# A change to a kernel

A Trainium2 kernel in raw Bass for eight cores. Each change is traced through the code before it is run; then its result is given, and at the end why.

## The inputs

From the reference program:

~~~python
D_MODEL = 1024
BATCH = 4
SEQ = 4096
DEPTH = 1
CHUNK = 64
N_META = 16
Q_BLOCK = 128
D_CONV = 512
CONV_WIDTH = 31
N_HEADS = 8
QK_NOPE = 64
QK_ROPE = 32
V_HEAD = 64
D_ATTN = N_HEADS * V_HEAD
Q_LORA = 384
KV_LORA = 256
ROPE_THETA = 10000.0
D_MIX = D_CONV + D_ATTN
D_IN = 2 * D_CONV + Q_LORA + KV_LORA + QK_ROPE
D_FF = 2816
FFN_CONV_WIDTH = 3
EPS = 1e-6
NEG = -1e30
def setup_inputs(seed: int = 0) -> dict:
    key = jax.random.key(seed)
    ks = jax.random.split(key, 24)
    f32 = jnp.float32
    def nrm(k, shape, scale):
        return jax.random.normal(k, shape, f32) * scale
    def gain(k, shape):
        return 1.0 + 0.02 * jax.random.normal(k, shape, f32)
    L = DEPTH
    return {
        'x': jax.random.normal(ks[0], (BATCH, SEQ, D_MODEL), f32),
        'meta_tokens': nrm(ks[1], (N_META, D_MODEL), 1.0),
        'mix_norm_g': gain(ks[2], (L, D_MODEL)),
        'w_in': nrm(ks[3], (L, D_MODEL, D_IN), D_MODEL ** -0.5),
        'q_norm_g': gain(ks[4], (L, Q_LORA)),
        'w_uq': nrm(ks[5], (L, Q_LORA, N_HEADS * (QK_NOPE + QK_ROPE)), Q_LORA ** -0.5),
        'kv_norm_g': gain(ks[6], (L, KV_LORA)),
        'w_ukv': nrm(ks[7], (L, KV_LORA, N_HEADS * (QK_NOPE + V_HEAD)), KV_LORA ** -0.5),
        'conv_w': nrm(ks[8], (L, CONV_WIDTH, D_CONV), CONV_WIDTH ** -0.5),
        'conv_b': nrm(ks[9], (L, D_CONV), 0.02),
        'conv_ln_g': gain(ks[10], (L, D_CONV)),
        'conv_ln_b': nrm(ks[11], (L, D_CONV), 0.02),
        'conv_out_g': gain(ks[12], (L, D_CONV)),
        'attn_out_g': gain(ks[13], (L, D_ATTN)),
        'w_out': nrm(ks[14], (L, D_MIX, D_MODEL), D_MIX ** -0.5),
        'ffn_norm_g': gain(ks[15], (L, D_MODEL)),
        'w_ffn_up': nrm(ks[16], (L, D_MODEL, 2 * D_FF), D_MODEL ** -0.5),
        'ffn_conv_w': nrm(ks[17], (L, FFN_CONV_WIDTH, 2 * D_FF), FFN_CONV_WIDTH ** -0.5),
        'ffn_conv_b': nrm(ks[18], (L, 2 * D_FF), 0.02),
        'w_ffn_down': nrm(ks[19], (L, D_FF, D_MODEL), D_FF ** -0.5),
        'final_norm_g': gain(ks[20], (D_MODEL,)),
    }
~~~

## The kernel

This version passes the check below. Parts that the changes do not touch are left out, as marked.

~~~python
import numpy as np
import ml_dtypes
from contextlib import ExitStack
import concourse.bass as bass
import concourse.mybir as mybir
from concourse.bass_utils import run_bass_kernel_spmd
F32 = mybir.dt.float32
BF = mybir.dt.bfloat16
AF = mybir.ActivationFunctionType
ALU = mybir.AluOpType
D = 1024
NWIN = 2080
HALO = 32
NOWN = 2048
NPRE = 2048
NMETA = 16
NK = NPRE + NMETA + NOWN
KOWN = NPRE + NMETA
EPS = 1e-6
SCALE = 96 ** -0.5
NEGM = -30000.0
UPAD = 30
V_GOUT = 0
V_CW = 8
V_CB = V_CW + 124
V_LG = V_CB + 4
V_LB = V_LG + 4
V_FW = V_LB + 4
V_FB = V_FW + 132
NV = V_FB + 44
FFN_MACROS = [[(32, 510), (542, 173)], [(715, 510), (1225, 173)], [(1398, 510), (1908, 172)]]
class Arena:
    def __init__(self, nc, lo=16512, hi=229344):
        self.nc = nc
        self.lo = lo
        self.hi = hi
        self.n = 0
    def _size(self, shape, dt):
        n = 1
        for x in shape[1:]:
            n *= x
        b = n * (2 if dt == BF else 4)
        return (b + 31) // 32 * 32
    def up(self, name, shape, dt=F32):
        sz = self._size(shape, dt)
        off = self.lo
        self.lo += sz
        assert self.lo <= self.hi, ("SBUF overflow", name, self.lo, self.hi)
        self.n += 1
        return self.nc.alloc_sbuf_tensor_at("%s_%d" % (name, self.n), list(shape), dt, offset=off)
    def down(self, name, shape, dt=F32):
        sz = self._size(shape, dt)
        self.hi -= sz
        assert self.lo <= self.hi, ("SBUF overflow", name, self.lo, self.hi)
        self.n += 1
        return self.nc.alloc_sbuf_tensor_at("%s_%d" % (name, self.n), list(shape), dt, offset=self.hi)
def blocks_of(n, bs=128):
    return [(r, min(bs, n - r)) for r in range(0, n, bs)]
def build():
    nc = bass.Bass("TRN2", target_bir_lowering=False)
    es = ExitStack()
    def dram(name, shape, dt=F32, out=False):
        return nc.dram_tensor(name, list(shape), dt, kind="ExternalOutput" if out else "ExternalInput")
    xw_d = dram("xw", [NWIN, D])
    xp_d = dram("xp", [NPRE, D])
    meta_d = dram("meta", [NMETA, D])
    csk_d = dram("csk", [128, 33, 32])
    csq_d = dram("csq", [128, 17, 32])
# ... lines 69 to 72 left out
    vecs_d = dram("vecs", [128, NV])
    gin_d = dram("gin", [128, D])
    gq_d = dram("gq", [128, 384])
    gkv_d = dram("gkv", [128, 256])
    gffn_d = dram("gffn", [128, D])
    gfin_d = dram("gfin", [128, D])
    win_d = dram("win", [128, 8, 1696])
# ... lines 80 to 86 left out
    A = Arena(nc)
    ident = A.up("ident", [128, 128], BF)
    onesm = A.up("onesm", [128, 128], BF)
    onecol = A.up("onecol", [128, 1], BF)
    onesf = A.up("onesf", [128, 64], F32)
    vecs = A.up("vecs", [128, NV])
    swT = A.up("swT", [128, 4, NWIN], BF)
    stat1 = A.up("stat1", [128, 34 * 3])
    statu = A.up("statu", [128, 50 * 3])
    statc = A.up("statc", [128, 18 * 6])
    statf = A.up("statf", [128, 18 * 3])
    statd = A.up("statd", [128, 18 * 3])
    ps = es.enter_context(nc.psum_tensor("ps", [128, 8, 512], F32))
    psb = ps.bitcast(BF)
    mark_persist = A.lo
    ckvnT = A.up("ckvnT", [128, 2, NK], BF)
    krotT = A.up("krotT", [32, NK], BF)
    cqnT = A.up("cqnT", [128, 3, NWIN], BF)
    wuq = A.up("wuq", [128, 3, 768], BF)
    wk = A.up("wk", [128, 2, 512], BF)
    wv = A.up("wv", [128, 2, 512], BF)
    mark_lat = A.lo
    diag = A.up("diag", [128, 4, 31, 128], BF)
    uT = A.up("uT", [128, 4, UPAD + NWIN], BF)
    mark1 = A.lo
    win = A.up("win", [128, 8, 1696], BF)
    gin = A.up("gin", [128, D])
    gq = A.up("gq", [128, 384])
    gkv = A.up("gkv", [128, 256])
    csk = A.up("csk", [128, 33, 32])
    csq = A.up("csq", [128, 17, 32])
    xts = [A.up("xt%d" % i, [128, D]) for i in range(3)]
    junk = A.up("junk", [128, D], BF)
    junku = A.up("junku", [128, 384], BF)
    nbs = [A.up("nb%d" % i, [128, D], BF) for i in range(2)]
    nTs = [A.up("nT%d" % i, [128, 8, 512], BF) for i in range(3)]
# ... lines 123 to 127 left out
    A.lo = mark1
# ... lines 129 to 133 left out
    A.lo = mark_lat
    wout = A.down("wout", [128, 8, D], BF)
    oT = A.down("oT", [128, 4, NWIN], BF)
    QT = A.up("QT", [128, 8, NWIN], BF)
# ... lines 138 to 146 left out
    A.lo = mark_persist
# ... lines 148 to 161 left out
    def sem(name):
        return es.enter_context(nc.semaphore(name))
    B1 = []
    for g in range(4):
        for bi, (r0, nb) in enumerate(blocks_of(512)):
# ... lines 167 to 170 left out
        for bi, (r0, nb) in enumerate(blocks_of(512)):
            B1.append((xw_d, HALO + g * 512 + r0, nb, r0, 6 + g, KOWN + g * 512 + r0, HALO + g * 512 + r0,
                       17 + g * 4 + bi, 1 + g * 4 + bi))
    NB1 = len(B1)
# ... lines 175 to 183 left out
    NU1 = len(U1)
    kv_order = [n for n, u in enumerate(U1) if u[1] == "kv"]
    q_order = [n for n, u in enumerate(U1) if u[1] == "q"]
    def units_of(b):
        return [n for n in (kv_at.get(b), q_at.get(b)) if n is not None]
    group_last = {}
    for b, blk in enumerate(B1):
        group_last[blk[4]] = b
    GL = []
    for g in range(5, 10):
        wcol = 0 if g == 5 else HALO + (g - 6) * 512
        ntok = HALO if g == 5 else 512
        for i in range(4):
            GL.append((g, i, wcol, ntok, group_last[g] + 5 + i))
    STEPS1 = max(NB1 + 9, GL[-1][4] + 2)
    s_ident = sem("ident_loaded")
    s_vecs = sem("vecs_loaded")
    s_mem = sem("pool_memsets")
    s_win = sem("win_loaded")
    s_w3 = sem("proj_weights_loaded")
    s_gains = sem("gains_loaded")
    s_x = [sem("x_loaded%d" % i) for i in range(3)]
    s_upad = sem("upad_zeroed")
    s_diag = sem("diag_built")
    s_xsq = sem("x_squared")
    s_xrt = sem("x_root")
    s_xrc = sem("x_rstd")
    s_nb = sem("x_normed")
    s_ptr = sem("x_transposed")
    s_nT = sem("nT_copied")
    s_plat = sem("lat_product")
    s_usq = sem("lat_squared")
    s_urt = sem("lat_root")
    s_urc = sem("lat_rstd")
    s_rope = sem("krot_parts")
    s_lat = sem("lat_normed")
    s_pltr = sem("lat_transposed")
    s_latT = sem("latT_copied")
    s_pglu = sem("glu_product")
    s_sig = sem("glu_sigmoid")
    s_glu = sem("glu_done")
    END1 = [(s_nT, NB1), (s_latT, NU1), (s_lat, NU1), (s_glu, 20), (s_diag, 124), (s_pltr, NU1), (s_pglu, 20), (s_nb, NB1)]
    C2 = [(0, HALO)] + [(HALO + g * 512, 512) for g in range(4)]
    s_pcv = sem("conv_product")
    s_y = sem("conv_biased")
    s_ybf = sem("conv_bf16")
    s_ysq = sem("conv_squared")
    s_pmean = sem("ln_mean")
    s_psq = sem("ln_meansq")
    s_mean = sem("ln_mean_copied")
    s_m2a = sem("ln_mean_squared")
# ... lines 235 to 258 left out
    def add_keys(h):
        for (c0, n) in key_tiles:
            U3.append(("K", h, c0, n))
# ... lines 262 to 296 left out
    NG, NE = len(gidx), len(eidx)
# ... lines 298 to 307 left out
    BL, UP, DN = [], [], []
# ... lines 309 to 320 left out
    NBL = [len(bl) for bl in BL]
# ... lines 322 to 345 left out
    s_pdn = sem("down_product")
    s_dadd = sem("down_added")
    s_dsq = sem("down_squared")
    s_drt = sem("down_root")
    s_drc = sem("down_rstd")
    s_dout = sem("down_out")
    s_out = sem("out_stored")
    NOUT = blo[3]
    def sp_program(e):
        e.dma_start(ident[:], ident_d.ap()).then_inc(s_ident, 16)
        e.dma_start(vecs[:], vecs_d.ap()).then_inc(s_vecs, 16)
        e.dma_start(gin[:], gin_d.ap()).then_inc(s_gains, 16)
        e.dma_start(gq[:], gq_d.ap()).then_inc(s_gains, 16)
        e.dma_start(gkv[:], gkv_d.ap()).then_inc(s_gains, 16)
        e.dma_start(csk[:], csk_d.ap()).then_inc(s_gains, 16)
        e.dma_start(csq[:], csq_d.ap()).then_inc(s_gains, 16)
        for b, (src, row, nb, r0, g, kcol, wcol, ck, cq) in enumerate(B1):
            if b >= 3:
                e.wait_ge(s_nb, b - 2)
            e.dma_start(xts[b % 3][:nb], src.ap()[row:row + nb, :]).then_inc(s_x[b % 3], 16)
        for (s, v) in END1 + END2:
            e.wait_ge(s, v)
        e.dma_start(csq3[:], csq4_d.ap()).then_inc(s_csq3, 16)
        for h in range(8):
            e.dma_start(QT[96:105, h, :], maskq_d.ap()).then_inc(s_msk, 16)
        for i in range(2):
            e.dma_start(KTs[i][96:105, :], maskk_d.ap()).then_inc(s_msk, 16)
            e.dma_start(KTs[i][64:96, :], krotT[:, :]).then_inc(s_msk, 16)
        for n in range(16):
            if n >= 2:
                e.wait_ge(s_wout, n - 1)
            kc, hf = n // 2, n % 2
            e.dma_start(wstage[n % 2][:], wout_d.ap()[:, kc, hf * 512:(hf + 1) * 512]).then_inc(s_wst[n % 2], 16)
        for (s, v) in END3:
            e.wait_ge(s, v)
        e.dma_start(gfin[:], gfin_d.ap()).then_inc(s_gains5, 16)
        e.dma_start(gffn[:], gffn_d.ap()).then_inc(s_gains5, 16)
        for mi in range(3):
            for k, (_, s, tok0, nb, col, hs) in enumerate(BL[mi]):
                n = blo[mi] + k
                if n >= 2:
                    e.wait_ge(s_h, 4 * (n - 1))
                e.dma_start(xt5[n % 2][:nb], xw_d.ap()[tok0:tok0 + nb, :]).then_inc(s_x5[n % 2], 16)
            for k, (_, s, tok0, nb, col, hs) in enumerate(BL[mi]):
                n = blo[mi] + k
                lo = max(tok0, s)
                e.wait_ge(s_dout, n + 1)
                e.dma_start(out_d.ap()[lo - HALO:tok0 + nb - HALO, :], outs[lo - tok0:nb, :]).then_inc(s_out, 16)
        e.wait_ge(s_out, 16 * NOUT)
    def pool_program(e):
        e.memset(onesm[:], 1.0 / 512.0).then_inc(s_mem, 1)
        e.memset(onecol[:], 1.0).then_inc(s_mem, 1)
        e.memset(onesf[:], 1.0).then_inc(s_mem, 1)
        for kc in range(8):
            e.dma_start(win[:, kc, :], win_d.ap()[:, kc, :], max_dma_last_dim=8192).then_inc(s_win, 16)
        for kc in range(3):
            e.dma_start(wuq[:, kc, :], wuq_d.ap()[:, kc, :], max_dma_last_dim=8192).then_inc(s_w3, 16)
        for kc in range(2):
            e.dma_start(wk[:, kc, :], wk_d.ap()[:, kc, :], max_dma_last_dim=8192).then_inc(s_w3, 16)
            e.dma_start(wv[:, kc, :], wv_d.ap()[:, kc, :], max_dma_last_dim=8192).then_inc(s_w3, 16)
        for (s, v) in END1 + END2:
            e.wait_ge(s, v)
        e.memset(rden[:], 0.0).then_inc(s_mem3, 1)
        e.memset(Vt[:, :, :, 64:65], 1.0).then_inc(s_mem3, 1)
        for (s, v) in END3:
            e.wait_ge(s, v)
        e.memset(actT[:], 0.0).then_inc(s_actz, 1)
        for mi in range(3):
            for k, (_, s, tok0, nb, col, hs) in enumerate(BL[mi]):
                n = blo[mi] + k
                if n >= 1:
                    e.wait_ge(s_pst, 2 * n)
                e.tensor_tensor(sqs[0][:, :, 0:nb], swT[:, :, tok0:tok0 + nb], swT[:, :, tok0:tok0 + nb], ALU.mult).then_inc(s_sq5, 1)
                e.tensor_tensor(sqs[1][:, :, 0:nb], oT[:, :, tok0:tok0 + nb], oT[:, :, tok0:tok0 + nb], ALU.mult).then_inc(s_sq5, 1)
            for j in range(22):
                w = mi * 22 + j
                if w >= 2:
                    e.wait_ge(s_pup, 2 * (w - 1))
                e.dma_start(wups[w % 2][:], wup_d.ap()[j], max_dma_last_dim=8192).then_inc(s_wup[w % 2], 16)
                if mi == 0:
                    e.dma_start(wdn[:, j, :], wdn_d.ap()[:, j, :], max_dma_last_dim=8192).then_inc(s_wdn, 16)
    def pe_stage1(e):
        e.wait_ge(s_ident, 16)
        glu_at = {gl[4]: m for m, gl in enumerate(GL)}
        for t in range(STEPS1):
            b = t - 7
            if 0 <= b < NB1:
                nb = B1[b][2]
                for n in units_of(b):
                    _, kind, k = U1[n]
                    tb = 2 + n % 2
                    e.wait_ge(s_lat, n + 1)
                    if n >= 2:
                        e.wait_ge(s_latT, n - 1)
                    if kind == "kv":
                        e.transpose(psb[:, tb, 0:nb], latkv[k % 2][:nb, 0:128], ident[:nb, :nb])
                        e.transpose(psb[:, tb, 128:128 + nb], latkv[k % 2][:nb, 128:256], ident[:nb, :nb])
                        e.transpose(psb[0:32, tb, 256:256 + nb], krot_sb[k % 2][:nb, 0:32], ident[:nb, :nb]).then_inc(s_pltr, 1)
                    else:
                        e.transpose(psb[:, tb, 0:nb], latq[k % 2][:nb, 0:128], ident[:nb, :nb])
                        e.transpose(psb[:, tb, 128:128 + nb], latq[k % 2][:nb, 128:256], ident[:nb, :nb])
                        e.transpose(psb[:, tb, 256:256 + nb], latq[k % 2][:nb, 256:384], ident[:nb, :nb]).then_inc(s_pltr, 1)
            if t in glu_at:
                m = glu_at[t]
                g, i, wcol, ntok, _ = GL[m]
                nT = nTs[g % 3]
                e.wait_ge(s_nT, group_last[g] + 1)
                if m >= 1:
                    e.wait_ge(s_glu, m)
                for kc in range(8):
                    e.matmul(ps[:, 6, 0:ntok], win[:, kc, i * 128:(i + 1) * 128], nT[:, kc, 0:ntok], start=(kc == 0), stop=(kc == 7))
                for kc in range(8):
                    mm = e.matmul(ps[:, 7, 0:ntok], win[:, kc, 512 + i * 128:512 + (i + 1) * 128], nT[:, kc, 0:ntok], start=(kc == 0), stop=(kc == 7))
                mm.then_inc(s_pglu, 1)
            b = t - 5
            if 0 <= b < NB1:
                nb, r0, g = B1[b][2], B1[b][3], B1[b][4]
                nT = nTs[g % 3]
                if b == 0:
                    e.wait_ge(s_win, 128)
                e.wait_ge(s_nT, b + 1)
                for n in units_of(b):
                    _, kind, k = U1[n]
                    bank = 4 + n % 2
                    if n >= 2:
                        e.wait_ge(s_lat, n - 1)
                    lo, w = (1408, 288) if kind == "kv" else (1024, 384)
                    for kc in range(8):
                        mm = e.matmul(ps[:nb, bank, 0:w], nT[:, kc, r0:r0 + nb], win[:, kc, lo:lo + w], start=(kc == 0), stop=(kc == 7))
                    mm.then_inc(s_plat, 1)
            b = t - 3
            if 0 <= b < NB1:
                nb = B1[b][2]
                e.wait_ge(s_nb, b + 1)
                if b >= 2:
                    e.wait_ge(s_nT, b - 1)
                for kc in range(8):
                    mm = e.transpose(psb[:, b % 2, kc * 128:kc * 128 + nb], nbs[b % 2][:nb, kc * 128:(kc + 1) * 128], ident[:nb, :nb])
                mm.then_inc(s_ptr, 1)
    def pe_stage2(e):
        for (s, v) in END1:
            e.wait_ge(s, v)
        e.wait_ge(s_mem, 3)
        for ti, (c0, n) in enumerate(C2):
            for i in range(4):
                k = ti * 4 + i
# ... lines 492 to 648 left out
        for k, (_, s, tok0, nb, col, hs) in enumerate(bl):
# ... lines 650 to 659 left out
    def pe_program(e):
        pe_stage1(e)
        pe_stage2(e)
        pe_stage3a(e)
        pe_stage3b(e)
        for mi in range(3):
            pe_stage5(e, mi)
    def act_stage1(e):
        glu_at = {gl[4] + 1: m for m, gl in enumerate(GL)}
        for t in range(STEPS1):
            b = t - 8
            if 0 <= b < NB1:
                nb, kcol, wcol = B1[b][2], B1[b][5], B1[b][6]
                for n in units_of(b):
                    tb = 2 + n % 2
                    e.wait_ge(s_pltr, n + 1)
                    if U1[n][1] == "kv":
                        src = psb[:, tb, 0:256].rearrange("p (k t) -> p k t", k=2)[:, :, 0:nb]
                        e.activation(ckvnT[:, :, kcol:kcol + nb], src, AF.Copy)
                        e.activation(krotT[0:32, kcol:kcol + nb], psb[0:32, tb, 256:256 + nb], AF.Copy).then_inc(s_latT, 1)
                    else:
                        src = psb[:, tb, 0:384].rearrange("p (k t) -> p k t", k=3)[:, :, 0:nb]
                        e.activation(cqnT[:, :, wcol:wcol + nb], src, AF.Copy).then_inc(s_latT, 1)
            if t in glu_at:
                m = glu_at[t]
                ntok = GL[m][3]
                e.wait_ge(s_pglu, m + 1)
                if m >= 2:
                    e.wait_ge(s_glu, m - 1)
                e.activation(sig_sb[m % 2][:, 0:ntok], ps[:, 7, 0:ntok], AF.Sigmoid).then_inc(s_sig, 1)
            b = t - 6
            if 0 <= b < NB1:
                nb = B1[b][2]
                for n in units_of(b):
                    w = 256 if U1[n][1] == "kv" else 384
                    e.wait_ge(s_plat, n + 1)
                    e.activation(junku[:nb, 0:w], ps[:nb, 4 + n % 2, 0:w], AF.Square, accum_out=statu[:nb, 3 * n + 0:3 * n + 1]).then_inc(s_usq, 1)
                    e.wait_ge(s_usq, n + 1)
                    e.activation(statu[:nb, 3 * n + 1:3 * n + 2], statu[:nb, 3 * n + 0:3 * n + 1], AF.Sqrt, bias=EPS, scale=1.0 / w).then_inc(s_urt, 1)
            b = t - 4
            if 0 <= b < NB1:
                nb, r0, g = B1[b][2], B1[b][3], B1[b][4]
                e.wait_ge(s_ptr, b + 1)
                if g >= 3 and r0 == 0:
                    e.wait_ge(s_plat, units_of(group_last[g - 3])[-1] + 1)
                    if g - 3 >= 5:
                        e.wait_ge(s_pglu, 4 * (g - 3 - 5) + 4)
                src = psb[:, b % 2, :].rearrange("p (k t) -> p k t", k=8)[:, :, 0:nb]
                e.activation(nTs[g % 3][:, :, r0:r0 + nb], src, AF.Copy).then_inc(s_nT, 1)
            b = t - 2
            if 0 <= b < NB1:
                nb = B1[b][2]
                e.wait_ge(s_xsq, b + 1)
                e.activation(stat1[:nb, 3 * b + 1:3 * b + 2], stat1[:nb, 3 * b + 0:3 * b + 1], AF.Sqrt, bias=EPS, scale=1.0 / D).then_inc(s_xrt, 1)
            b = t - 1
            if 0 <= b < NB1:
                nb = B1[b][2]
                e.wait_ge(s_x[b % 3], 16 * (b // 3 + 1))
                e.activation(junk[:nb], xts[b % 3][:nb], AF.Square, accum_out=stat1[:nb, 3 * b + 0:3 * b + 1]).then_inc(s_xsq, 1)
    def act_stage2(e):
        for (s, v) in END1:
            e.wait_ge(s, v)
        e.wait_ge(s_vecs, 16)
        for ti, (c0, n) in enumerate(C2):
            for i in range(4):
                k = ti * 4 + i
                e.wait_ge(s_pcv, k + 1)
                if ti >= 1:
                    e.wait_ge(s_t1, 4 * (ti - 1) + i + 1)
                    e.wait_ge(s_psq, ti)
                e.activation(y_sb[:, i, 0:n], ps[:, k % 4, 0:n], AF.Identity, bias=vecs[:, V_CB + i:V_CB + i + 1]).then_inc(s_y, 1)
                e.wait_ge(s_y, k + 1)
                e.activation(ysq[:, i, 0:n], y_sb[:, i, 0:n], AF.Square).then_inc(s_ysq, 1)
            e.wait_ge(s_pmean, ti + 1)
            if ti >= 1:
                e.wait_ge(s_t2, 4 * ti)
            e.activation(stat[:, 0, 0:n], ps[:, 4, 0:n], AF.Copy).then_inc(s_mean, 1)
            e.activation(stat[:, 1, 0:n], ps[:, 4, 0:n], AF.Square).then_inc(s_m2a, 1)
            e.wait_ge(s_var, 2 * ti + 2)
            e.activation(stat[:, 1, 0:n], stat[:, 1, 0:n], AF.Sqrt).then_inc(s_sq2, 1)
            for i in range(4):
                k = ti * 4 + i
                e.wait_ge(s_t2, k + 1)
                e.activation(swT[:, i, c0:c0 + n], tmp2[k % 2][:, 0:n], AF.Silu, bias=vecs[:, V_LB + i:V_LB + i + 1],
                             scale=vecs[:, V_LG + i:V_LG + i + 1]).then_inc(s_sw, 1)
    def act_stage3a(e):
        for (s, v) in END2:
            e.wait_ge(s, v)
        e.wait_ge(s_mem3, 2)
        for bi, (c0, nk) in enumerate(key_blocks):
            e.wait_ge(s_pv0, bi + 1)
            src = ps[:nk, 6 + bi % 2, :].rearrange("p (h d) -> p h d", h=8)
            e.activation(Vt[:nk, bi, :, 0:64], src, AF.Copy).then_inc(s_v, 1)
        for t in range(17 + 3):
            bi = t - 3
            if bi >= 0:
                c0, nb = win_blocks[bi]
                e.wait_ge(s_pqt, bi + 1)
                src = psb[0:96, 4 + bi % 2, :].rearrange("p (h t) -> p h t", h=8)[:, :, 0:nb]
                e.activation(QT[0:96, :, c0:c0 + nb], src, AF.Copy).then_inc(s_qt, 1)
            bi = t - 1
            if 0 <= bi < 17:
                c0, nb = win_blocks[bi]
                for half in range(2):
# ... lines 764 to 767 left out
                    dst = qbf[bi % 2][:nb, half * 384:(half + 1) * 384].rearrange("p (h d) -> p h d", h=4)
                    e.activation(dst[:, :, 0:64], src[:, :, 0:64], AF.Copy).then_inc(s_qn, 1)
    def act_stage3b(e):
        for u, un in enumerate(U3):
            if un[0] != "G":
                continue
            _, h, qc, nq, grp, first, last = un
            g = gidx[u]
            gs, nk, qo = len(grp), grp[0][1], grp[0][4]
            b0 = 2 * (slot[u] % 3)
            e.wait_ge(s_qk, g + 1)
            if g >= 2:
                e.wait_ge(s_pv, g - 1)
            e.activation(PTs[g % 2][:nk, 0:gs, qo:nq], ps[:nk, b0:b0 + gs, qo:nq], AF.Exp, scale=SCALE).then_inc(s_exp, 1)
    def act_stage5(e, mi):
        bl = BL[mi]
# ... lines 784 to 787 left out
        for t in range(len(bl) + 7):
            k = t - 7
            if 0 <= k < len(bl):
# ... lines 791 to 795 left out
                src = psb[:, 4 + k % 2, :].rearrange("p (k t) -> p k t", k=8)[:, :, 0:nb]
                e.activation(nT2[:, :, col:col + nb], src, AF.Copy).then_inc(s_nT2, 1)
            k = t - 5
            if 0 <= k < len(bl):
                n = n0 + k
                nb, hs = bl[k][3], bl[k][5]
                e.wait_ge(s_h, 4 * n + 4)
                e.activation(junk5[:nb], h1[:nb, hs, :], AF.Square, accum_out=statf[:nb, 3 * n + 0:3 * n + 1]).then_inc(s_hsq, 1)
                e.wait_ge(s_hsq, n + 1)
                e.activation(statf[:nb, 3 * n + 1:3 * n + 2], statf[:nb, 3 * n + 0:3 * n + 1], AF.Sqrt, bias=EPS, scale=1.0 / D).then_inc(s_hrt, 1)
            k = t - 2
            if 0 <= k < len(bl):
                n = n0 + k
                nb = bl[k][3]
                for z in range(2):
                    e.wait_ge(s_pst, 2 * n + z + 1)
                    e.activation(statc[:nb, 6 * n + 3 * z:6 * n + 3 * z + 1], ps[:nb, 6 + z, 0:1], AF.Copy).then_inc(s_cst, 1)
                    e.wait_ge(s_cst, 2 * n + z + 1)
                    e.activation(statc[:nb, 6 * n + 3 * z + 1:6 * n + 3 * z + 2], statc[:nb, 6 * n + 3 * z:6 * n + 3 * z + 1], AF.Sqrt, bias=EPS, scale=1.0 / 512).then_inc(s_crt, 1)
        NU = len(UP[mi])
        for t in range(NU + 2):
# ... lines 817 to 825 left out
            if k < NU:
# ... lines 827 to 831 left out
                for z in range(2):
                    cc = j + 22 * z
                    e.activation(accs[2 * (uq % 2) + z][:, 0:n], ps[:, 2 * (k % 3) + z, 2:n + 2], AF.Identity,
                                 bias=vecs[:, V_FB + cc:V_FB + cc + 1], scale=vecs[:, V_FW + cc * 3 + 2:V_FW + cc * 3 + 3]).then_inc(s_acc, 1)
        for k in range(len(bl)):
            n = n0 + k
            nb, hs = bl[k][3], bl[k][5]
            e.wait_ge(s_dadd, 2 * n + 2)
            e.activation(junk5[:nb], h1[:nb, hs, :], AF.Square, accum_out=statd[:nb, 3 * n + 0:3 * n + 1]).then_inc(s_dsq, 1)
            e.wait_ge(s_dsq, n + 1)
            e.activation(statd[:nb, 3 * n + 1:3 * n + 2], statd[:nb, 3 * n + 0:3 * n + 1], AF.Sqrt, bias=EPS, scale=1.0 / D).then_inc(s_drt, 1)
    def act_program(e):
        act_stage1(e)
        act_stage2(e)
        act_stage3a(e)
        act_stage3b(e)
        for mi in range(3):
            act_stage5(e, mi)
    def dve_stage1(e):
        e.memset(uT[:, :, 0:UPAD], 0.0).then_inc(s_upad, 1)
        e.wait_ge(s_vecs, 16)
        e.wait_ge(s_ident, 16)
        glu_at = {gl[4] + 1: m for m, gl in enumerate(GL)}
        for t in range(STEPS1):
            if t in glu_at:
                m = glu_at[t]
                g, i, wcol, ntok, _ = GL[m]
                e.wait_ge(s_sig, m + 1)
                e.tensor_tensor(uT[:, i, UPAD + wcol:UPAD + wcol + ntok], ps[:, 6, 0:ntok], sig_sb[m % 2][:, 0:ntok], ALU.mult).then_inc(s_glu, 1)
            b = t - 6
            if 0 <= b < NB1:
                nb, ck, cq = B1[b][2], B1[b][7], B1[b][8]
                for n in units_of(b):
                    _, kind, k = U1[n]
                    bank = 4 + n % 2
                    e.wait_ge(s_urt, n + 1)
                    e.reciprocal(statu[:nb, 3 * n + 2:3 * n + 3], statu[:nb, 3 * n + 1:3 * n + 2]).then_inc(s_urc, 1)
                    e.wait_ge(s_urc, n + 1)
                    if kind == "kv":
                        if k >= 2:
                            e.wait_ge(s_pltr, kv_order[k - 2] + 1)
                        x1 = ps[:nb, bank, 256:272]
                        x2 = ps[:nb, bank, 272:288]
                        cos = csk[:nb, ck, 0:16]
                        sin = csk[:nb, ck, 16:32]
                        kr = krot_sb[k % 2]
                        e.tensor_tensor(rtmp[:nb, 0, :], x1, cos, ALU.mult).then_inc(s_rope, 1)
                        e.tensor_tensor(rtmp[:nb, 1, :], x2, sin, ALU.mult).then_inc(s_rope, 1)
                        e.wait_ge(s_rope, 6 * k + 2)
                        e.tensor_tensor(kr[:nb, 0:16], rtmp[:nb, 0, :], rtmp[:nb, 1, :], ALU.subtract).then_inc(s_rope, 1)
                        e.tensor_tensor(rtmp[:nb, 2, :], x2, cos, ALU.mult).then_inc(s_rope, 1)
                        e.tensor_tensor(rtmp[:nb, 3, :], x1, sin, ALU.mult).then_inc(s_rope, 1)
                        e.wait_ge(s_rope, 6 * k + 5)
                        e.tensor_tensor(kr[:nb, 16:32], rtmp[:nb, 2, :], rtmp[:nb, 3, :], ALU.add).then_inc(s_rope, 1)
                        e.scalar_tensor_tensor(latkv[k % 2][:nb, 0:256], ps[:nb, bank, 0:256], statu[:nb, 3 * n + 2:3 * n + 3], gkv[:nb], ALU.mult, ALU.mult).then_inc(s_lat, 1)
                    else:
                        if k >= 2:
                            e.wait_ge(s_pltr, q_order[k - 2] + 1)
                        e.scalar_tensor_tensor(latq[k % 2][:nb, 0:384], ps[:nb, bank, 0:384], statu[:nb, 3 * n + 2:3 * n + 3], gq[:nb], ALU.mult, ALU.mult).then_inc(s_lat, 1)
            b = t - 2
            if 0 <= b < NB1:
                nb = B1[b][2]
                if b == 0:
                    e.wait_ge(s_gains, 16 * 5)
                e.wait_ge(s_xrt, b + 1)
                e.reciprocal(stat1[:nb, 3 * b + 2:3 * b + 3], stat1[:nb, 3 * b + 1:3 * b + 2]).then_inc(s_xrc, 1)
                e.wait_ge(s_xrc, b + 1)
                if b >= 2:
                    e.wait_ge(s_ptr, b - 1)
                e.scalar_tensor_tensor(nbs[b % 2][:nb], xts[b % 3][:nb], stat1[:nb, 3 * b + 2:3 * b + 3], gin[:nb], ALU.mult, ALU.mult).then_inc(s_nb, 1)
            if t in (4, 8, 12, 16):
                i = t // 4 - 1
                for k in range(31):
                    c = V_CW + i * 31 + k
                    e.tensor_scalar(diag[:, i, k, :], ident[:], vecs[:, c:c + 1], None, ALU.mult).then_inc(s_diag, 1)
    def dve_stage2(e):
        for (s, v) in END1:
            e.wait_ge(s, v)
        for ti, (c0, n) in enumerate(C2):
            for i in range(4):
                k = ti * 4 + i
                e.wait_ge(s_y, k + 1)
                if ti >= 1:
                    e.wait_ge(s_pmean, ti)
                e.tensor_copy(ybf[:, i, 0:n], y_sb[:, i, 0:n]).then_inc(s_ybf, 1)
            m2 = stat[:, 1, 0:n]
            e.wait_ge(s_m2a, ti + 1)
            e.wait_ge(s_psq, ti + 1)
            e.tensor_tensor(m2, ps[:, 5, 0:n], m2, ALU.subtract).then_inc(s_var, 1)
            e.wait_ge(s_var, 2 * ti + 1)
            e.tensor_scalar(m2, m2, EPS, None, ALU.add).then_inc(s_var, 1)
            e.wait_ge(s_sq2, ti + 1)
            e.reciprocal(stat[:, 2, 0:n], m2).then_inc(s_rs, 1)
            e.wait_ge(s_rs, ti + 1)
            for i in range(4):
                k = ti * 4 + i
                t = tmp2[k % 2][:, 0:n]
                if k >= 2:
                    e.wait_ge(s_sw, k - 1)
                e.tensor_tensor(t, y_sb[:, i, 0:n], stat[:, 0, 0:n], ALU.subtract).then_inc(s_t1, 1)
                e.wait_ge(s_t1, k + 1)
                e.tensor_tensor(t, t, stat[:, 2, 0:n], ALU.mult).then_inc(s_t2, 1)
    def dve_stage3a(e):
        for (s, v) in END2:
            e.wait_ge(s, v)
        for n in range(16):
            kc, hf = n // 2, n % 2
            e.wait_ge(s_wst[n % 2], 16 * (n // 2 + 1))
            e.tensor_scalar(wout[:, kc, hf * 512:(hf + 1) * 512], wstage[n % 2][:], vecs[:, V_GOUT + kc:V_GOUT + kc + 1], None, ALU.mult).then_inc(s_wout, 1)
        e.wait_ge(s_csq3, 16)
        for bi in range(17):
            c0, nb = win_blocks[bi]
            for half in range(2):
# ... lines 945 to 952 left out
                t = [rt3[:nb, i, 0:4, :] for i in range(4)]
                e.tensor_tensor(t[0], x1, cos, ALU.mult).then_inc(s_qr, 1)
                e.tensor_tensor(t[1], x2, sin, ALU.mult).then_inc(s_qr, 1)
                e.wait_ge(s_qr, 6 * k + 2)
                e.tensor_tensor(dst[:, :, 64:80], t[0], t[1], ALU.subtract).then_inc(s_qr, 1)
                e.tensor_tensor(t[2], x2, cos, ALU.mult).then_inc(s_qr, 1)
                e.tensor_tensor(t[3], x1, sin, ALU.mult).then_inc(s_qr, 1)
                e.wait_ge(s_qr, 6 * k + 5)
                e.tensor_tensor(dst[:, :, 80:96], t[2], t[3], ALU.add).then_inc(s_qr, 1)
    def dve_stage3b(e):
        for t in range(len(U3) + 11):
            u = t - 10
            if u in eidx:
# ... lines 966 to 968 left out
                e.wait_ge(s_obc, n + 1)
                e.tensor_tensor(oT[po:po + 64, h // 2, qc:qc + nq], osbs[n % 2][0:64, 0:nq], ps[0:64, 7, 0:nq], ALU.mult).then_inc(s_omul, 1)
            u = t - 5
            if u in eidx:
# ... lines 973 to 977 left out
                else:
                    e.wait_ge(s_mem3, 2)
                e.reciprocal(rden[64:65, 0:nq], osbs[n % 2][64:65, 0:nq]).then_inc(s_orc, 1)
            u = t - 4
            if u in eidx:
                _, h, qc, nq = U3[u]
                n = eidx[u]
                e.wait_ge(s_pv, sum(1 for x in gidx if x < u))
                if n >= 2:
                    e.wait_ge(s_omul, n - 1)
# ... lines 988 to 995 left out
    def dve_stage5(e, mi):
# ... lines 997 to 1003 left out
        for t in range(len(bl) + 6):
            k = t - 5
            if 0 <= k < len(bl):
                n = n0 + k
                nb, hs = bl[k][3], bl[k][5]
                e.wait_ge(s_hrt, n + 1)
                e.reciprocal(statf[:nb, 3 * n + 2:3 * n + 3], statf[:nb, 3 * n + 1:3 * n + 2]).then_inc(s_hrc, 1)
                e.wait_ge(s_hrc, n + 1)
                if n >= 1:
                    e.wait_ge(s_pn2, n)
                e.scalar_tensor_tensor(n2t[:nb], h1[:nb, hs, :], statf[:nb, 3 * n + 2:3 * n + 3], gffn[:nb], ALU.mult, ALU.mult).then_inc(s_n2, 1)
            k = t - 4
            if 0 <= k < len(bl):
                n = n0 + k
                nb, hs = bl[k][3], bl[k][5]
                for z in range(2):
                    e.wait_ge(s_crt, 2 * n + z + 1)
                    e.reciprocal(statc[:nb, 6 * n + 3 * z + 2:6 * n + 3 * z + 3], statc[:nb, 6 * n + 3 * z + 1:6 * n + 3 * z + 2]).then_inc(s_crc, 1)
                e.wait_ge(s_crc, 2 * n + 2)
                e.wait_ge(s_pmix, n + 1)
                e.wait_ge(s_x5[n % 2], 16 * (n // 2 + 1))
                if mi >= 1:
                    e.wait_ge(s_dout, blo[mi - 1] + min(hs + 1, NBL[mi - 1]))
                for half in range(2):
                    hv = h1[:nb, hs, half * 512:(half + 1) * 512]
                    e.scalar_tensor_tensor(hv, ps[:nb, half, :], statc[:nb, 6 * n + 2:6 * n + 3], xt5[n % 2][:nb, half * 512:(half + 1) * 512], ALU.mult, ALU.add).then_inc(s_h, 1)
                    e.wait_ge(s_h, 4 * n + 2 * half + 1)
                    e.scalar_tensor_tensor(hv, ps[:nb, 2 + half, :], statc[:nb, 6 * n + 5:6 * n + 6], hv, ALU.mult, ALU.add).then_inc(s_h, 1)
        NU = len(UP[mi])
        for t in range(NU + 2):
            k = t - 2
            if 0 <= k < NU:
# ... lines 1036 to 1038 left out
                if mi >= 1 and k == 0:
                    e.wait_ge(s_pdn, n0)
                e.tensor_tensor(actT[:, j, c0 + 2:c0 + 2 + n], sgs[uq % 2][:, 0:n], accs[2 * (uq % 2) + 1][:, 0:n], ALU.mult).then_inc(s_act, 1)
            k = t - 1
            if 0 <= k < NU:
                uq = mi * 44 + k
                j, si, c0, n = UP[mi][k]
                for z in range(2):
# ... lines 1047 to 1049 left out
                    e.wait_ge(s_acc, 2 * uq + 2)
                    e.scalar_tensor_tensor(ac, ps[:, bank, 1:n + 1], vecs[:, V_FW + cc * 3 + 1:V_FW + cc * 3 + 2], ac, ALU.mult, ALU.add).then_inc(s_tap, 1)
                    e.wait_ge(s_tap, 4 * uq + 2 * z + 1)
                    e.scalar_tensor_tensor(ac, ps[:, bank, 0:n], vecs[:, V_FW + cc * 3:V_FW + cc * 3 + 1], ac, ALU.mult, ALU.add).then_inc(s_tap, 1)
# ... lines 1054 to 1073 left out
    def dve_program(e):
        dve_stage1(e)
        dve_stage2(e)
        dve_stage3a(e)
        dve_stage3b(e)
        for mi in range(3):
            dve_stage5(e, mi)
# ... lines 1081 to 1088 left out
def _rows(v, n):
    return np.ascontiguousarray(np.asarray(v, np.float32).reshape(n, 128).T)
# ... lines 1091 to 1095 left out
    vecs = np.zeros((128, NV), np.float32)
# ... lines 1097 to 1130 left out
def _cs_table(pos, nblk_rows):
    inv = 1.0 / (10000.0 ** (np.arange(0, 32, 2, dtype=np.float32) / np.float32(32)))
    inv = inv.astype(np.float32)
    out = np.zeros((128, len(pos), 32), np.float32)
    for b, p in enumerate(pos):
        ang = (np.asarray(p, np.float32)[:, None] * inv[None, :]).astype(np.float32)
        out[:len(p), b, 0:16] = np.cos(ang)
        out[:len(p), b, 16:32] = np.sin(ang)
    return out
def _prep_core(inp, b, s):
# ... lines 1141 to 1164 left out
    c4[:, :, 0:64] = np.tile(m["csq"][:, :, 0:16], (1, 1, 4))
    c4[:, :, 64:128] = np.tile(m["csq"][:, :, 16:32], (1, 1, 4))
# ... lines 1167 to 1175 left out
_NC_CACHE = {}
# ... lines 1177 to 1192 left out
~~~

## The check

Each version is built for the chip and then run in the instruction-level simulator with its race detector on. The run must end, and the outputs must be finite and agree with the reference within bounds. A version can fail by a data race, a semaphore race, a deadlock, NaN or inf, wrong values, a read of memory that it has not written, or a refusal by the build. The simulator fills memory that was never written with NaN and refuses most reads of bytes that still belong to an earlier tile.

## Change 1, to the kernel above

~~~diff
--- before.py
+++ after.py
@@ -96,6 +96,7 @@
     statc = A.up("statc", [128, 18 * 6])
     statf = A.up("statf", [128, 18 * 3])
     statd = A.up("statd", [128, 18 * 3])
+    mhalf = A.up("mhalf", [128, 4])
     ps = es.enter_context(nc.psum_tensor("ps", [128, 8, 512], F32))
     psb = ps.bitcast(BF)
     mark_persist = A.lo
@@ -195,25 +196,36 @@
         ntok = HALO if g == 5 else 512
         for i in range(4):
             GL.append((g, i, wcol, ntok, group_last[g] + 5 + i))
+    def on_dve(b):
+        return b < 17 and b % 2 == 1
+    def n_dve(b):
+        return sum(on_dve(x) for x in range(b))
+    def n_act(b):
+        return b - n_dve(b)
     STEPS1 = max(NB1 + 9, GL[-1][4] + 2)
     s_ident = sem("ident_loaded")
     s_vecs = sem("vecs_loaded")
     s_mem = sem("pool_memsets")
-    s_win = sem("win_loaded")
+    s_wkv = sem("win_kv_loaded")
+    s_wq = sem("win_q_loaded")
+    s_wglu = sem("win_glu_loaded")
+    s_gin = sem("gin_loaded")
     s_w3 = sem("proj_weights_loaded")
     s_gains = sem("gains_loaded")
     s_x = [sem("x_loaded%d" % i) for i in range(3)]
     s_upad = sem("upad_zeroed")
     s_diag = sem("diag_built")
+    s_mhalf = sem("minus_half_set")
     s_xsq = sem("x_squared")
-    s_xrt = sem("x_root")
+    s_xme = sem("x_mean_eps")
     s_xrc = sem("x_rstd")
     s_nb = sem("x_normed")
     s_ptr = sem("x_transposed")
-    s_nT = sem("nT_copied")
+    s_nT = sem("nT_copied_act")
+    s_nTb = sem("nT_copied_dve")
     s_plat = sem("lat_product")
     s_usq = sem("lat_squared")
-    s_urt = sem("lat_root")
+    s_ume = sem("lat_mean_eps")
     s_urc = sem("lat_rstd")
     s_rope = sem("krot_parts")
     s_lat = sem("lat_normed")
@@ -222,7 +234,7 @@
     s_pglu = sem("glu_product")
     s_sig = sem("glu_sigmoid")
     s_glu = sem("glu_done")
-    END1 = [(s_nT, NB1), (s_latT, NU1), (s_lat, NU1), (s_glu, 20), (s_diag, 124), (s_pltr, NU1), (s_pglu, 20), (s_nb, NB1)]
+    END1 = [(s_nT, n_act(NB1)), (s_nTb, n_dve(NB1)), (s_latT, NU1), (s_lat, NU1), (s_glu, 20), (s_diag, 124), (s_pltr, NU1), (s_pglu, 20), (s_nb, NB1)]
     C2 = [(0, HALO)] + [(HALO + g * 512, 512) for g in range(4)]
     s_pcv = sem("conv_product")
     s_y = sem("conv_biased")
@@ -352,17 +364,21 @@
     s_out = sem("out_stored")
     NOUT = blo[3]
     def sp_program(e):
+        e.dma_start(xts[0][:], xp_d.ap()[0:128, :]).then_inc(s_x[0], 16)
+        e.dma_start(gin[:], gin_d.ap()).then_inc(s_gin, 16)
         e.dma_start(ident[:], ident_d.ap()).then_inc(s_ident, 16)
-        e.dma_start(vecs[:], vecs_d.ap()).then_inc(s_vecs, 16)
-        e.dma_start(gin[:], gin_d.ap()).then_inc(s_gains, 16)
-        e.dma_start(gq[:], gq_d.ap()).then_inc(s_gains, 16)
-        e.dma_start(gkv[:], gkv_d.ap()).then_inc(s_gains, 16)
-        e.dma_start(csk[:], csk_d.ap()).then_inc(s_gains, 16)
-        e.dma_start(csq[:], csq_d.ap()).then_inc(s_gains, 16)
         for b, (src, row, nb, r0, g, kcol, wcol, ck, cq) in enumerate(B1):
             if b >= 3:
                 e.wait_ge(s_nb, b - 2)
-            e.dma_start(xts[b % 3][:nb], src.ap()[row:row + nb, :]).then_inc(s_x[b % 3], 16)
+            if b >= 1:
+                e.dma_start(xts[b % 3][:nb], src.ap()[row:row + nb, :]).then_inc(s_x[b % 3], 16)
+            if b == 1:
+                e.dma_start(gkv[:], gkv_d.ap()).then_inc(s_gains, 16)
+                e.dma_start(csk[:], csk_d.ap()).then_inc(s_gains, 16)
+            if b == 2:
+                e.dma_start(vecs[:], vecs_d.ap()).then_inc(s_vecs, 16)
+                e.dma_start(gq[:], gq_d.ap()).then_inc(s_gains, 16)
+                e.dma_start(csq[:], csq_d.ap()).then_inc(s_gains, 16)
         for (s, v) in END1 + END2:
             e.wait_ge(s, v)
         e.dma_start(csq3[:], csq4_d.ap()).then_inc(s_csq3, 16)
@@ -396,13 +412,42 @@
         e.memset(onesm[:], 1.0 / 512.0).then_inc(s_mem, 1)
         e.memset(onecol[:], 1.0).then_inc(s_mem, 1)
         e.memset(onesf[:], 1.0).then_inc(s_mem, 1)
+        e.memset(mhalf[:], -0.5).then_inc(s_mhalf, 1)
+        e.dma_start(win[:, :, 1408:1696], win_d.ap()[:, :, 1408:1696], max_dma_last_dim=8192).then_inc(s_wkv, 16)
+        e.dma_start(win[:, :, 1024:1408], win_d.ap()[:, :, 1024:1408], max_dma_last_dim=8192).then_inc(s_wq, 16)
         for kc in range(8):
-            e.dma_start(win[:, kc, :], win_d.ap()[:, kc, :], max_dma_last_dim=8192).then_inc(s_win, 16)
+            e.dma_start(win[:, kc, 0:1024], win_d.ap()[:, kc, 0:1024], max_dma_last_dim=8192).then_inc(s_wglu, 16)
         for kc in range(3):
             e.dma_start(wuq[:, kc, :], wuq_d.ap()[:, kc, :], max_dma_last_dim=8192).then_inc(s_w3, 16)
         for kc in range(2):
             e.dma_start(wk[:, kc, :], wk_d.ap()[:, kc, :], max_dma_last_dim=8192).then_inc(s_w3, 16)
             e.dma_start(wv[:, kc, :], wv_d.ap()[:, kc, :], max_dma_last_dim=8192).then_inc(s_w3, 16)
+        e.wait_ge(s_mhalf, 1)
+        e.wait_ge(s_mem, 3)
+        for t in range(STEPS1):
+            b = t - 6
+            if 0 <= b < NB1:
+                nb = B1[b][2]
+                for n in units_of(b):
+                    e.wait_ge(s_usq, n + 1)
+                    e.tensor_scalar(statu[:nb, 3 * n + 1:3 * n + 2], statu[:nb, 3 * n:3 * n + 1], EPS, None, ALU.add).then_inc(s_ume, 1)
+                    e.wait_ge(s_ume, n + 1)
+                    e.tensor_tensor(statu[:nb, 3 * n + 2:3 * n + 3], statu[:nb, 3 * n + 1:3 * n + 2], mhalf[:nb, 0:1], ALU.pow).then_inc(s_urc, 1)
+            b = t - 1
+            if 0 <= b < NB1:
+                nb = B1[b][2]
+                e.wait_ge(s_xsq, b + 1)
+                e.tensor_scalar(stat1[:nb, 3 * b + 1:3 * b + 2], stat1[:nb, 3 * b:3 * b + 1], EPS, None, ALU.add).then_inc(s_xme, 1)
+                e.wait_ge(s_xme, b + 1)
+                e.tensor_tensor(stat1[:nb, 3 * b + 2:3 * b + 3], stat1[:nb, 3 * b + 1:3 * b + 2], mhalf[:nb, 0:1], ALU.pow).then_inc(s_xrc, 1)
+            if t >= 3:
+                if t == 3:
+                    e.wait_ge(s_ident, 16)
+                    e.wait_ge(s_vecs, 16)
+                for d in range(4 * (t - 3), min(124, 4 * (t - 2))):
+                    i, k = d // 31, d % 31
+                    c = V_CW + i * 31 + k
+                    e.tensor_scalar(diag[:, i, k, :], ident[:], vecs[:, c:c + 1], None, ALU.mult).then_inc(s_diag, 1)
         for (s, v) in END1 + END2:
             e.wait_ge(s, v)
         e.memset(rden[:], 0.0).then_inc(s_mem3, 1)
@@ -449,7 +494,11 @@
                 m = glu_at[t]
                 g, i, wcol, ntok, _ = GL[m]
                 nT = nTs[g % 3]
-                e.wait_ge(s_nT, group_last[g] + 1)
+                e.wait_ge(s_nT, n_act(group_last[g] + 1))
+                if n_dve(group_last[g] + 1):
+                    e.wait_ge(s_nTb, n_dve(group_last[g] + 1))
+                if m == 0:
+                    e.wait_ge(s_wglu, 128)
                 if m >= 1:
                     e.wait_ge(s_glu, m)
                 for kc in range(8):
@@ -462,13 +511,18 @@
                 nb, r0, g = B1[b][2], B1[b][3], B1[b][4]
                 nT = nTs[g % 3]
                 if b == 0:
-                    e.wait_ge(s_win, 128)
-                e.wait_ge(s_nT, b + 1)
+                    e.wait_ge(s_wkv, 16)
+                if on_dve(b):
+                    e.wait_ge(s_nTb, n_dve(b + 1))
+                else:
+                    e.wait_ge(s_nT, n_act(b + 1))
                 for n in units_of(b):
                     _, kind, k = U1[n]
                     bank = 4 + n % 2
                     if n >= 2:
                         e.wait_ge(s_lat, n - 1)
+                    if kind == "q" and k == 0:
+                        e.wait_ge(s_wq, 16)
                     lo, w = (1408, 288) if kind == "kv" else (1024, 384)
                     for kc in range(8):
                         mm = e.matmul(ps[:nb, bank, 0:w], nT[:, kc, r0:r0 + nb], win[:, kc, lo:lo + w], start=(kc == 0), stop=(kc == 7))
@@ -478,7 +532,10 @@
                 nb = B1[b][2]
                 e.wait_ge(s_nb, b + 1)
                 if b >= 2:
-                    e.wait_ge(s_nT, b - 1)
+                    if on_dve(b - 2):
+                        e.wait_ge(s_nTb, n_dve(b - 1))
+                    else:
+                        e.wait_ge(s_nT, n_act(b - 1))
                 for kc in range(8):
                     mm = e.transpose(psb[:, b % 2, kc * 128:kc * 128 + nb], nbs[b % 2][:nb, kc * 128:(kc + 1) * 128], ident[:nb, :nb])
                 mm.then_inc(s_ptr, 1)
@@ -693,29 +750,26 @@
                 for n in units_of(b):
                     w = 256 if U1[n][1] == "kv" else 384
                     e.wait_ge(s_plat, n + 1)
-                    e.activation(junku[:nb, 0:w], ps[:nb, 4 + n % 2, 0:w], AF.Square, accum_out=statu[:nb, 3 * n + 0:3 * n + 1]).then_inc(s_usq, 1)
-                    e.wait_ge(s_usq, n + 1)
-                    e.activation(statu[:nb, 3 * n + 1:3 * n + 2], statu[:nb, 3 * n + 0:3 * n + 1], AF.Sqrt, bias=EPS, scale=1.0 / w).then_inc(s_urt, 1)
+                    if n >= 1:
+                        e.wait_ge(s_usq, n)
+                    e.activation(junku[:nb, 0:w], ps[:nb, 4 + n % 2, 0:w], AF.Square, scale=w ** -0.5, accum_out=statu[:nb, 3 * n + 0:3 * n + 1]).then_inc(s_usq, 1)
             b = t - 4
-            if 0 <= b < NB1:
+            if 0 <= b < NB1 and not on_dve(b):
                 nb, r0, g = B1[b][2], B1[b][3], B1[b][4]
                 e.wait_ge(s_ptr, b + 1)
-                if g >= 3 and r0 == 0:
+                if g >= 3 and r0 <= 128:
                     e.wait_ge(s_plat, units_of(group_last[g - 3])[-1] + 1)
                     if g - 3 >= 5:
                         e.wait_ge(s_pglu, 4 * (g - 3 - 5) + 4)
                 src = psb[:, b % 2, :].rearrange("p (k t) -> p k t", k=8)[:, :, 0:nb]
                 e.activation(nTs[g % 3][:, :, r0:r0 + nb], src, AF.Copy).then_inc(s_nT, 1)
-            b = t - 2
-            if 0 <= b < NB1:
-                nb = B1[b][2]
-                e.wait_ge(s_xsq, b + 1)
-                e.activation(stat1[:nb, 3 * b + 1:3 * b + 2], stat1[:nb, 3 * b + 0:3 * b + 1], AF.Sqrt, bias=EPS, scale=1.0 / D).then_inc(s_xrt, 1)
             b = t - 1
             if 0 <= b < NB1:
                 nb = B1[b][2]
                 e.wait_ge(s_x[b % 3], 16 * (b // 3 + 1))
-                e.activation(junk[:nb], xts[b % 3][:nb], AF.Square, accum_out=stat1[:nb, 3 * b + 0:3 * b + 1]).then_inc(s_xsq, 1)
+                if b >= 1:
+                    e.wait_ge(s_xsq, b)
+                e.activation(junk[:nb], xts[b % 3][:nb], AF.Square, scale=D ** -0.5, accum_out=stat1[:nb, 3 * b + 0:3 * b + 1]).then_inc(s_xsq, 1)
     def act_stage2(e):
         for (s, v) in END1:
             e.wait_ge(s, v)
@@ -849,8 +903,6 @@
             act_stage5(e, mi)
     def dve_stage1(e):
         e.memset(uT[:, :, 0:UPAD], 0.0).then_inc(s_upad, 1)
-        e.wait_ge(s_vecs, 16)
-        e.wait_ge(s_ident, 16)
         glu_at = {gl[4] + 1: m for m, gl in enumerate(GL)}
         for t in range(STEPS1):
             if t in glu_at:
@@ -864,8 +916,8 @@
                 for n in units_of(b):
                     _, kind, k = U1[n]
                     bank = 4 + n % 2
-                    e.wait_ge(s_urt, n + 1)
-                    e.reciprocal(statu[:nb, 3 * n + 2:3 * n + 3], statu[:nb, 3 * n + 1:3 * n + 2]).then_inc(s_urc, 1)
+                    if n == 0:
+                        e.wait_ge(s_gains, 16 * 4)
                     e.wait_ge(s_urc, n + 1)
                     if kind == "kv":
                         if k >= 2:
@@ -888,22 +940,25 @@
                         if k >= 2:
                             e.wait_ge(s_pltr, q_order[k - 2] + 1)
                         e.scalar_tensor_tensor(latq[k % 2][:nb, 0:384], ps[:nb, bank, 0:384], statu[:nb, 3 * n + 2:3 * n + 3], gq[:nb], ALU.mult, ALU.mult).then_inc(s_lat, 1)
+            b = t - 4
+            if 0 <= b < NB1 and on_dve(b):
+                nb, r0, g = B1[b][2], B1[b][3], B1[b][4]
+                e.wait_ge(s_ptr, b + 1)
+                if g >= 3 and r0 <= 128:
+                    e.wait_ge(s_plat, units_of(group_last[g - 3])[-1] + 1)
+                    if g - 3 >= 5:
+                        e.wait_ge(s_pglu, 4 * (g - 3 - 5) + 4)
+                src = psb[:, b % 2, :].rearrange("p (k t) -> p k t", k=8)[:, :, 0:nb]
+                e.tensor_copy(nTs[g % 3][:, :, r0:r0 + nb], src).then_inc(s_nTb, 1)
             b = t - 2
             if 0 <= b < NB1:
                 nb = B1[b][2]
                 if b == 0:
-                    e.wait_ge(s_gains, 16 * 5)
-                e.wait_ge(s_xrt, b + 1)
-                e.reciprocal(stat1[:nb, 3 * b + 2:3 * b + 3], stat1[:nb, 3 * b + 1:3 * b + 2]).then_inc(s_xrc, 1)
+                    e.wait_ge(s_gin, 16)
                 e.wait_ge(s_xrc, b + 1)
                 if b >= 2:
                     e.wait_ge(s_ptr, b - 1)
                 e.scalar_tensor_tensor(nbs[b % 2][:nb], xts[b % 3][:nb], stat1[:nb, 3 * b + 2:3 * b + 3], gin[:nb], ALU.mult, ALU.mult).then_inc(s_nb, 1)
-            if t in (4, 8, 12, 16):
-                i = t // 4 - 1
-                for k in range(31):
-                    c = V_CW + i * 31 + k
-                    e.tensor_scalar(diag[:, i, k, :], ident[:], vecs[:, c:c + 1], None, ALU.mult).then_inc(s_diag, 1)
     def dve_stage2(e):
         for (s, v) in END1:
             e.wait_ge(s, v)
~~~

### Trace

1. Inventory in diff order.
 - `mhalf` [128,4] F32 is added to the persistent arena.
 - `on_dve`, `n_dve` and `n_act` split the nT copies. `s_win`, `s_xrt` and `s_urt` go; `s_wkv`, `s_wq`, `s_wglu`, `s_gin`, `s_mhalf`, `s_xme`, `s_ume` and `s_nTb` come; END1 is adapted.
 - SP: the first x load is hoisted, and gains and vecs are spread over b=1 and b=2.
 - Pool: memset of `mhalf`, `win` loaded in column parts, and a loop doing EPS add, `pow` and the diag build.
 - PE: waits are split by `on_dve`, and the weight waits are split.
 - ACT: Sqrt is removed, Square takes a scale, self-waits are added, and only even copies (or b>=17) remain.
 - DVE: reciprocals and diag are removed, odd copies are added, and the vecs and ident waits are dropped.

2. Space. `mhalf` is 16 bytes, padded to 32. The stage 1 printed sum: from 16512, persistent 20640 bytes (608 of them `statu`) plus 32 gives 37184; latents 45856 give 83040; diag 31744 and uT 16896 give 131680; win to nTs 83968 give 215648. That leaves 13696 bytes to 229344 for the five unprinted lines, which hold small latq, latkv, krot, rtmp and sig buffers. The later phases are partly unprinted and their growth is 32 bytes.

3. The split. `on_dve` is true for b=1,3,...,15, eight blocks. The own-block tables (ck from 17, groups 6 to 9, GL starting with group 5) give NB1=34, with b=16 the meta block and b=17 the halo. So n_dve(34)=8 and n_act(34)=26. END1 waits for 26 and 8, exactly the copies issued.

4. PSUM banks 0 and 1. PE writes bank b%2 after the copy of b-2. At b=3: `on_dve(1)`, wait s_nTb >= n_dve(2)=1. At b=2: s_nT >= n_act(1)=1. At b=17: on_dve(15), s_nTb >= n_dve(16)=8. At b=18: s_nT >= n_act(17)=9, the copies 0,2,...,16. At b=19: n_act(18)=10. All exact. While b<17 ACT reads only bank 0 and DVE only bank 1, so no bank meets two readers. The block b=17 goes to ACT on bank 1 after PE rewrote it, behind s_ptr.

5. nT slots: can a copy overwrite a slot PE still reads? For g=3 the slot is 0. Block 12 (r0=0) is on ACT and 13 (r0=128) on DVE; both meet `r0 <= 128` and wait s_plat past group 0's last unit. Blocks 14 and 15 follow on the same two engines, behind those waits. Group 4 is block 16, r0=0, waiting for group 1; group 5 waits for group 2. Groups 8 and 9 are all ACT and add s_pglu >= 4 and 8. The widened condition closes the DVE half.

6. PE reads of nT. The projection of b waits n_dve(b+1) or n_act(b+1): b=1 gives s_nTb 1, b=2 gives s_nT 2, b=33 gives s_nT 26. GLU for group 5 waits n_act(18)=10 and s_nTb 8. All writers are covered.

7. Weights. `win` columns 1408:1696 arrive under s_wkv 16, one DMA; 1024:1408 under s_wq 16, waited at the first q unit; 0:1024 under s_wglu, 8 × 16 = 128, waited at m=0. Later reads sit behind these on PE. Intermediate counts are not waited for, which matters because the Trainium skill states that only the full count of a DMA semaphore shows landed data. These loads cast F32 to BF and stay on the Pool queue, where casting belongs.

8. SP loads. `xts[0]` is loaded from xp rows 0:128 on s_x[0]; the loop skips b=0, so b=3 makes 32, and ACT waits 16*(b//3+1). B1[0] itself is unprinted. s_gains has four DMAs (gkv, csk, gq, csq), waited as 64 at n=0. `gin` has its own semaphore, waited at 16. vecs is issued at b=2, before any s_nb wait that concerns it. DVE's dropped vecs wait: its stage 1 no longer reads vecs, and later stages follow END1's s_diag 124, which Pool reaches only after s_vecs and s_ident.

9. Statistics. ACT writes column 3n with Square of x*w**-0.5, so the sum is the mean. Pool waits s_usq n+1, adds EPS into 3n+1, waits s_ume n+1 on itself, and raises to -0.5 into 3n+2. DVE waits s_urc n+1. The x chain is alike with D**-0.5, s_xme and s_xrc. This equals 1/sqrt(mean+EPS), which agrees with the former formula. `mhalf` is read after s_mhalf 1. Consecutive Pool instructions are separated by semaphore waits.

10. Removed self-waits. The Sqrt used to wait s_usq n+1, which also ordered `junku`. Now unit n waits s_usq >= n before writing junku, and block b waits s_xsq >= b before junk. WAW is closed. Bank 4+n%2: ACT's Square ends before DVE reads, through s_usq, Pool and s_urc; PE rewrites only after s_lat n-1. xts reuse after s_nb b-2 follows both readers, since s_nb follows s_xrc and s_xsq.

11. Could Pool's new in-order loop close a cycle? At t=1 it needs s_xsq 1, which ACT produces at t=1 from x[0]. At t=3 it needs ident and vecs, issued by SP before its first s_nb wait at b=3. At t=6 it needs s_usq 1: ACT step 6, from PE step 5, from ACT's copy in step 4 and s_wkv. DVE step 6 waits s_urc 1 from Pool step 6 and s_gains 64, already issued. Steady t=20: Pool needs ACT step 20, whose Square of b=14 needs PE step 19; PE step 20's s_lat wait points at DVE step 20, which needs Pool step 20 and hence ACT up to its Square, and that depends on PE step 19 only. ACT's glu wait (t=23) needs PE step 22. DVE's copy of b=t-4 needs PE step t-1. SP's x block b needs s_nb b-2, DVE step b-1, while ACT uses it at step b+1. No cycle.

12. Diag on Pool. Steps t=3..33 issue d from 4*(t-3) to min(124, 4*(t-2)): the last is 120..123. Count 124. STEPS1 is at least 43, so all run, and END1 agrees. All reads of diag follow END1.

13. Overlays after END1. Buffers from mark1 are reused in stage 2. win and nTs readers are covered by s_pglu, s_pltr and both copy counts; junk by s_nb; junku, gq, csk and gkv by s_lat. The csq load is covered by s_gains 64 ahead of the s_lat counts. Pool's late stat work writes persistent tensors and is implied by s_lat and s_nb.

14. Operand legality. Pool touches SBUF only (statu, stat1, mhalf, ident, vecs, diag), so its lack of a PSUM port is respected. The DVE copy reads bf16 PSUM and writes SBUF, which the Trainium skill allows. Whether Pool's `tensor_tensor` takes `ALU.pow` the Trainium skill does not say; this remains the one open point.

15. Weighing. No count, slot or bank failed. The riskiest new access is DVE's copy into nTs for block 13, closed by the `r0 <= 128` s_plat wait. Residual risk lies in `pow` on Pool and the unprinted lines. The forecast is a pass.

Verdict before the run: it passes the check (chance of passing: 83 in 100).

### Result

The version passed the check. It also gave the right result on a Trainium2 chip.

## Why change 1 passed

A near version failed with a data race:

~~~text
PsumBankConflict: PSUM bank conflict (core 0): DVE READ(ps) and the earlier Activation READ(ps) both use PSUM bank 0, partitions 0-31, and nothing orders them: the earlier instruction is Activation instruction #4 and engine DVE is only synchronized with Activation instructions through #2.
Prior Instruction I-11105 : ACT Activation out=[dt.bfloat16@nT0_34_76_set:[[4096, 128], [512, 4], [1, 128]]] in=[dt.bfloat16@ps_set:[[8192, 128], [1, 512]], 0, 1, 0] func=ActivationFunctionType.Copy  update:S[nT_low_copied]++1
[cut]
~~~

From that version to this one (the hunks that bear on the fault; 4 others are left out):

~~~diff
--- before.py
+++ after.py
@@ -197,4 +197,10 @@
         for i in range(4):
             GL.append((g, i, wcol, ntok, group_last[g] + 5 + i))
+    def on_dve(b):
+        return b < 17 and b % 2 == 1
+    def n_dve(b):
+        return sum(on_dve(x) for x in range(b))
+    def n_act(b):
+        return b - n_dve(b)
     STEPS1 = max(NB1 + 9, GL[-1][4] + 2)
     s_ident = sem("ident_loaded")
@@ -524,6 +533,8 @@
                 e.wait_ge(s_nb, b + 1)
                 if b >= 2:
-                    e.wait_ge(s_nT, b - 1)
-                    e.wait_ge(s_nTb, b - 1)
+                    if on_dve(b - 2):
+                        e.wait_ge(s_nTb, n_dve(b - 1))
+                    else:
+                        e.wait_ge(s_nT, n_act(b - 1))
                 for kc in range(8):
                     mm = e.transpose(psb[:, b % 2, kc * 128:kc * 128 + nb], nbs[b % 2][:nb, kc * 128:(kc + 1) * 128], ident[:nb, :nb])
@@ -744,13 +755,13 @@
                     e.activation(junku[:nb, 0:w], ps[:nb, 4 + n % 2, 0:w], AF.Square, scale=w ** -0.5, accum_out=statu[:nb, 3 * n + 0:3 * n + 1]).then_inc(s_usq, 1)
             b = t - 4
-            if 0 <= b < NB1:
+            if 0 <= b < NB1 and not on_dve(b):
                 nb, r0, g = B1[b][2], B1[b][3], B1[b][4]
                 e.wait_ge(s_ptr, b + 1)
-                if g >= 3 and r0 == 0:
+                if g >= 3 and r0 <= 128:
                     e.wait_ge(s_plat, units_of(group_last[g - 3])[-1] + 1)
                     if g - 3 >= 5:
                         e.wait_ge(s_pglu, 4 * (g - 3 - 5) + 4)
-                src = psb[:, b % 2, :].rearrange("p (k t) -> p k t", k=8)[:, 0:4, 0:nb]
-                e.activation(nTs[g % 3][:, 0:4, r0:r0 + nb], src, AF.Copy).then_inc(s_nT, 1)
+                src = psb[:, b % 2, :].rearrange("p (k t) -> p k t", k=8)[:, :, 0:nb]
+                e.activation(nTs[g % 3][:, :, r0:r0 + nb], src, AF.Copy).then_inc(s_nT, 1)
             b = t - 1
             if 0 <= b < NB1:
@@ -931,13 +942,13 @@
                         e.scalar_tensor_tensor(latq[k % 2][:nb, 0:384], ps[:nb, bank, 0:384], statu[:nb, 3 * n + 2:3 * n + 3], gq[:nb], ALU.mult, ALU.mult).then_inc(s_lat, 1)
             b = t - 4
-            if 0 <= b < NB1:
+            if 0 <= b < NB1 and on_dve(b):
                 nb, r0, g = B1[b][2], B1[b][3], B1[b][4]
                 e.wait_ge(s_ptr, b + 1)
-                if g >= 3 and r0 == 0:
+                if g >= 3 and r0 <= 128:
                     e.wait_ge(s_plat, units_of(group_last[g - 3])[-1] + 1)
                     if g - 3 >= 5:
                         e.wait_ge(s_pglu, 4 * (g - 3 - 5) + 4)
-                src = psb[:, b % 2, :].rearrange("p (k t) -> p k t", k=8)[:, 4:8, 0:nb]
-                e.tensor_copy(nTs[g % 3][:, 4:8, r0:r0 + nb], src).then_inc(s_nTb, 1)
+                src = psb[:, b % 2, :].rearrange("p (k t) -> p k t", k=8)[:, :, 0:nb]
+                e.tensor_copy(nTs[g % 3][:, :, r0:r0 + nb], src).then_inc(s_nTb, 1)
             b = t - 2
             if 0 <= b < NB1:
~~~

The place that could most easily have broken is the evacuation of PSUM banks 0 and 1 by two engines. The rule comes from the PSUM skill page and the message agrees: ScalarE and VectorE may not access one bank and quadrant together, reads included, even at disjoint columns.

The near version let both engines copy every block b from `psb[:, b % 2, :]`: ACT took `[:, 0:4, 0:nb]` and DVE `[:, 4:8, 0:nb]`. At block 0 each copy waited only for `s_ptr` 1, so nothing ordered the two reads. The message names that pair on bank 0. Its ACT output pattern `[512, 4], [1, 128]` is the four-chunk copy. Activation #4 is the copy of block 0, after the Squares of blocks 0, 1 and 2. DVE, at its own copy of block 0, had followed ACT only through #2, the Square of block 1.

Here `on_dve(b)` gives each block one reader. Up to block 16 ACT reads bank 0 and DVE bank 1. ACT first reads bank 1 at block 17, after PE waited `s_nTb` for 8 and raised `s_ptr`. PE's bank reuse and projection waits count the matching engine. `r0 <= 128` guards the first copy of each engine into a reused nT slot. No chip run of the near version is shown.

The trace in hindsight. Step 4 decided it, with step 5 closing slot reuse; their counts 8, 9, 10 and the waits of 4 and 8 on `s_pglu` recount correctly.

Step 9: "Consecutive Pool instructions are separated by semaphore waits" is false; the four diag `tensor_scalar`s of one trip have no wait between them. The instructions that depend on each other, the EPS add and its `pow`, do have one.

Step 11: "PE step 20's s_lat wait points at DVE step 20" is false. Its `s_lat` waits, for blocks 13 and 15, both need unit 13, made at DVE step 19. The absence of a cycle stands.

The block tables of steps 3 and 8 and the space left for stage 1 in step 2 rest on unprinted lines. The result settles the doubt in step 14: `pow` on Pool was accepted, and ran on the chip.

To carry over. When PSUM evacuation is shared between ScalarE and VectorE, check that each bank and quadrant has one reader at a time, since disjoint columns do not help. Then check that every wait counts copies on the engine that made them.
